# Transformer layer: mixer branches, squared-ReLU MLP and RMS norms, split-precision matmuls

A Trainium2 kernel in Tile, and a series of changes to it. Each change is traced through the code, then its result is given.

The kernel holds 1024 tokens by 1024 channels on chip and runs nearly every large product as three matmuls over high and low parts that ScalarE and VectorE split off. Attention runs over four pairs of heads and eight query blocks each, while generators in `fillq` (next pair's projections, convolution branch, deferred group norms) are advanced between the blocks by `fill` and finished by `drain`. The branch outputs are split into `mixed`, multiplied by `wo`, added to `x`, normalized, transposed into `n2` and passed through the MLP in blocks of two hidden chunks. Most large buffers share the tags "N" (16 slots), "QK" (6), "QC" (2) and "VY" (10) of pool `L`, and small pools and PSUM banks serve the rest. Tile derives all semaphores from the accesses; a tile waits for a slot of its tag until an earlier tile's last reader has finished.

## The inputs

The reference program's inputs, by name, type and shape:

~~~text
x: float32 [1, 1024, 1024]
mix_norm_g: float32 [1, 1024]
w_in: float32 [1, 1024, 2816]
rel_bias: float32 [1, 8, 257]
conv_w: float32 [1, 3, 256]
sg_ln_g: float32 [1, 256]
sg_ln_b: float32 [1, 256]
sg_w: float32 [1, 4, 128, 128]
sg_b: float32 [1, 4, 128]
group_norm_g: float32 [1, 1024]
w_out: float32 [1, 1024, 1024]
mlp_norm_g: float32 [1, 1024]
w_up: float32 [1, 1024, 4096]
w_down: float32 [1, 4096, 1024]
final_norm_g: float32 [1024]
~~~

## The kernel

This version passes the check below.

~~~python
from contextlib import ExitStack
import concourse.bass as bass
import concourse.tile as tile
from concourse import mybir
from concourse._compat import with_exitstack
from concourse.masks import make_identity
F32 = mybir.dt.float32
F32R = mybir.dt.float32r
AF = mybir.ActivationFunctionType
ALU = mybir.AluOpType
AX = mybir.AxisListType
PSUM = bass.MemoryType.PSUM
P = 128
T = 1024
D = 1024
NT = T // P
NK = D // P
HD = 64
NH = 8
CLIP = 128
EPS = 1e-6
NEG = -1e30
HALF = 512
C_V, C_BG, C_CG, C_XH, C_SU = 1024, 1536, 1792, 2048, 2304
NF = 4096 // P
TUNE = {"rate": [[2] * 16, [2] * 16, [2] * 16, [3] * 16], "a": 1, "pool": 0, "defer": 1, "drain": 1}
@with_exitstack
def trunk(ctx, tc, x, mix_g, w_in, rb_rev, conv_w, sg_ln_g, sg_ln_b, sg_w, sg_b,
          gn_g, w_out, mlp_g, w_up, w_down, fin_g, out):
    nc = tc.nc
    V, A, G, PE = nc.vector, nc.scalar, nc.gpsimd, nc.tensor
    load = nc.sync.dma_start
    const = ctx.enter_context(tc.tile_pool(name="const", bufs=1))
    W = ctx.enter_context(tc.tile_pool(name="W", bufs=2))
    L = ctx.enter_context(tc.tile_pool(name="L", bufs=1))
    sm = ctx.enter_context(tc.tile_pool(name="sm", bufs=8))
    SLOTS = {"N": 16, "QK": 6, "QC": 2, "VY": 10}
    def big(tag, shape, dt, name):
        return L.tile(shape, dt, tag=tag, bufs=SLOTS[tag], name=name)
    def raw_tile(shape, name):
        return W.tile(shape, F32, tag="wr", bufs=3, name=name)
    def split(raw, hi, lo):
        A.activation(hi, raw, AF.Copy)
        V.tensor_tensor(lo, raw, hi.bitcast(F32), op=ALU.subtract)
    def split_bg(raw, hi, lo):
        A.activation(hi, raw, AF.Copy)
        (G if TUNE["pool"] else V).tensor_tensor(lo, raw, hi.bitcast(F32), op=ALU.subtract)
    def load_w(src, name, raw=None, split=split):
        if raw is None:
            raw = raw_tile([P, NK, P], f"wr_{name}")
        load(raw, src.rearrange("(k p) m -> p k m", p=P))
        hi = W.tile([P, NK, P], F32R, tag="wh", name=f"wh_{name}")
        lo = W.tile([P, NK, P], F32R, tag="wl", name=f"wl_{name}")
        split(raw, hi, lo)
        return hi, lo
    def mm3(ps, sh, sl, mh, ml, start, stop):
        PE.matmul(ps, lhsT=sh, rhs=mh, start=start, stop=False)
        PE.matmul(ps, lhsT=sh, rhs=ml, start=False, stop=False)
        PE.matmul(ps, lhsT=sl, rhs=mh, start=False, stop=stop)
    ident = const.tile([P, P], F32, name="ident")
    make_identity(nc, ident)
    eps_t = const.tile([P, 1], F32, name="eps_t")
    G.memset(eps_t, EPS)
    mhalf = const.tile([P, 16], F32, name="mhalf")
    G.memset(mhalf, -0.5)
    cols = const.tile([P, 20], F32, name="cols")
    gneg = const.tile([P, 8], F32, name="gneg")
    ones = const.tile([P, P], F32R, name="ones")
    dram = ctx.enter_context(tc.tile_pool(name="dram", bufs=1, space=bass.MemoryType.DRAM))
    toep = dram.tile([NH, P, 384], F32, name="toep")
    def rstd_of(ss, n, scale):
        ms = sm.tile([P, 16], F32, tag="ms", name="ms")
        V.tensor_scalar(ms[:, :n], ss, scale, EPS, op0=ALU.mult, op1=ALU.add)
        r = sm.tile([P, 16], F32, tag="rs", name="rs")
        G.tensor_tensor(r[:, :n], ms[:, :n], mhalf[:, :n], op=ALU.pow)
        return r[:, :n]
    def rms_rows(src, g_bc, dst):
        ss = sm.tile([P, 1], F32, tag="ss", name="ss")
        A.activation(dst, src, AF.Square, accum_out=ss)
        r = rstd_of(ss, 1, 1.0 / D)
        V.scalar_tensor_tensor(dst, src, r, g_bc, op0=ALU.mult, op1=ALU.mult)
    class Rows:
        def __init__(self, name, tags):
            self.name = name
            self.tags = tags
            self.h = {}
            self.l = {}
        def alloc(self, hf, kp):
            if (hf, kp) not in self.h:
                tag = self.tags(hf, kp)
                self.h[hf, kp] = big(tag, [P, 2, HALF], F32R, f"{self.name}h{hf}{kp}")
                self.l[hf, kp] = big(tag, [P, 2, HALF], F32R, f"{self.name}l{hf}{kp}")
        def put(self, hf, kp, sl, ps):
            h, l = self.h[hf, kp], self.l[hf, kp]
            A.activation(h[:, :, sl], ps, AF.Copy)
            V.tensor_tensor(l[:, :, sl], ps, h.bitcast(F32)[:, :, sl], op=ALU.subtract)
        def hi(self, hf, k):
            return self.h[hf, k // 2][:, k % 2, :]
        def lo(self, hf, k):
            return self.l[hf, k // 2][:, k % 2, :]
    mixed = Rows("mx", lambda hf, kp: "QK" if kp == 3 or (hf, kp) == (0, 0) else "N")
    attn = ExitStack()
    AP_ = attn.enter_context(tc.tile_pool(name="att", bufs=2))
    psA = attn.enter_context(tc.tile_pool(name="psA", bufs=2, space=PSUM, reuse_waits="tile"))
    ring = {"tags": ["acc"], "i": 0}
    def acc_tile(name, tag=None):
        if tag is None:
            ring["i"] += 1
            tag = ring["tags"][ring["i"] % len(ring["tags"])]
        return psA.tile([P, 1024 if tag == "S" else HALF], F32, tag=tag, bufs=2,
                        name=name)[:, :HALF]
    def tmp(name, dt=F32, m=HALF):
        return AP_.tile([P, HALF], dt, tag="tmp", bufs=4, name=name)[:, :m]
    def wide(name):
        return psA.tile([P, 1024], F32, tag="S", bufs=2, name=name)
    n = Rows("n", lambda hf, kp: "N")
    v2 = {}
    gmix = big("VY", [P, D], F32, "gmix")
    def load_moving(c0, m, name, place):
        kk = 1024 // m
        out_ = []
        for j in range(NK // kk):
            raw = raw_tile([P, kk, m], f"wr_{name}{j}")
            load(raw, w_in[j * kk * P:(j + 1) * kk * P, c0:c0 + m].rearrange("(k p) m -> p k m", p=P))
            hi, lo = place(j, kk, m)
            split(raw, hi, lo)
            out_ += [(hi[:, i, :], lo[:, i, :]) for i in range(kk)]
        return out_
    def place_w(name):
        return lambda j, kk, m: (W.tile([P, kk, m], F32R, tag="wh", name=f"{name}h{j}"),
                                 W.tile([P, kk, m], F32R, tag="wl", name=f"{name}l{j}"))
    def place_v(j, kk, m):
        if j == 3:
            return place_w("wv")(j, kk, m)
        return [big("QK", [P, kk, m], F32R, f"wv{a}{j}") for a in "hl"]
    def token_proj(t, ws, m, name):
        hf, sl = t // 4, slice((t % 4) * P, (t % 4 + 1) * P)
        ps = acc_tile(name)[:, :m]
        for k in range(NK):
            mm3(ps, n.hi(hf, k)[:, sl], n.lo(hf, k)[:, sl], ws[k][0], ws[k][1],
                k == 0, k == NK - 1)
        return ps
    ring["tags"] = ["acc", "PT", "acc"]
    vf = []
    for t in range(NT):
        hf, sl = t // 4, slice((t % 4) * P, (t % 4 + 1) * P)
        for kp in range(4):
            n.alloc(hf, kp)
        xt = raw_tile([P, D], f"x{t}")
        load(xt, x[t * P:(t + 1) * P, :])
        if t == 0:
            load(gmix, mix_g.partition_broadcast(P))
        xn = big("VY", [P, D], F32, f"xn{t}")
        rms_rows(xt, gmix, xn)
        ps = wide(f"xT{t}").rearrange("p (k m) -> p k m", k=NK)
        for k in range(NK):
            PE.transpose(ps[:, k, :], xn[:, k * P:(k + 1) * P], ident)
        for kp in range(4):
            n.put(hf, kp, sl, ps[:, 2 * kp:2 * kp + 2, :])
        if t == 0:
            wv = load_moving(C_V, 512, "wv", place_v)
            vf = [big("VY", [P, NT, P], F32, f"vf{p}") for p in range(4)]
        ps = token_proj(t, wv, 512, f"v{t}")
        for p in range(4):
            A.activation(vf[p][:, t, :], ps[:, p * P:(p + 1) * P], AF.Copy)
    def expand_v(p):
        v4 = vf[p].rearrange("p t (h e) -> p t h e", h=2)
        for hf in range(2):
            v2[p, hf] = big("VY", [P, 4, 2, P], F32R, f"v2{p}{hf}")
            for j in range(2):
                src = v4[:, 4 * hf:4 * hf + 4, j]
                dst = v2[p, hf][:, :, j]
                A.activation(dst[:, :, 0:HD], src, AF.Copy)
                V.tensor_tensor(dst[:, :, HD:P], src, dst.bitcast(F32)[:, :, 0:HD], op=ALU.subtract)
    rows = tmp("rows", m=P)
    load(rows[0:8, :], gn_g.rearrange("(c p) -> c p", p=P))
    load(rows[8:14, :], conv_w.rearrange("j (c p) -> (j c) p", p=P))
    load(rows[14:18, :], sg_b)
    ps = acc_tile("colsT")
    PE.transpose(ps[:, 0:18], rows[0:18, :], ident[0:18, 0:18])
    V.tensor_copy(cols[:, 0:18], ps[:, 0:18])
    V.tensor_scalar(gneg, ps[:, 0:8], -0.5, None, op0=ALU.mult)
    gcol = cols[:, 0:8]
    tmpc = tmp("tmpc", m=P)
    G.memset(tmpc, 0.0)
    G.memset(tmpc[0:64, 0:64], 1.0 / HD)
    G.memset(tmpc[64:128, 64:128], 1.0 / HD)
    V.tensor_copy(ones, tmpc)
    sel = tmp("sel8", m=P)
    G.memset(sel, 1.0)
    for j in range(2):
        v = sel[0:8, j * HD:(j + 1) * HD]
        G.affine_select(out=v, in_=v, pattern=[[0, HD]], compare_op=ALU.is_ge, fill=0.0,
                        base=-4 * j, channel_multiplier=1)
        G.affine_select(out=v, in_=v, pattern=[[0, HD]], compare_op=ALU.is_ge, fill=0.0,
                        base=4 * j + 3, channel_multiplier=-1)
    sel8 = AP_.tile([8, P], F32R, tag="sel8", bufs=1, name="sel8")
    V.tensor_copy(sel8, sel[0:8, :])
    mask8 = AP_.tile([8, 4], F32, tag="mask8", bufs=1, name="mask8")
    V.tensor_tensor(mask8, ident[0:8, 0:4], ident[0:8, 4:8], op=ALU.add)
    tmpd = tmp("tmpd", m=P)
    G.memset(tmpd, 0.0)
    G.memset(tmpd[0:1, 64:128], 1.0)
    crow = AP_.tile([P, P], F32R, tag="crow", bufs=1, name="crow")
    V.tensor_copy(crow, tmpd)
    tmpe = tmp("tmpe", m=64)
    G.memset(tmpe, NEG)
    cneg = AP_.tile([P, 64], F32R, tag="cneg", bufs=1, name="cneg")
    V.tensor_copy(cneg, tmpe)
    for h2 in range(4):
        rbt = raw_tile([P, 2, 257], f"rbt{h2}")
        load(rbt, rb_rev[2 * h2:2 * h2 + 2, :].partition_broadcast(P))
        vt = big("VY", [P, 2, 384], F32, f"vt{h2}")
        G.memset(vt, 0.0)
        for j in range(2):
            V.tensor_scalar(vt[:, j, 127:384], rbt[:, j, :], rbt[:, j, 0:1], None, op0=ALU.subtract)
        load(toep[2 * h2:2 * h2 + 2].rearrange("h p i -> p h i"), vt)
    def bias_tile(h):
        b = AP_.tile([P, 256], F32, tag="bias", name=f"bias{h}")
        flat = toep[h].rearrange("p i -> (p i)")
        load(b, flat[127:127 + P * 383].rearrange("(p i) -> p i", i=383)[:, 0:256])
        G.memset(b[0:64, 192:256], NEG)
        return b
    def chan_proj(hf, w, name):
        ps = acc_tile(name)
        for k in range(NK):
            mm3(ps, w[0][:, k, :], w[1][:, k, :], n.hi(hf, k), n.lo(hf, k), k == 0, k == NK - 1)
            yield
        return ps
    fillq = []
    def fill(cnt):
        while cnt > 0 and fillq:
            try:
                next(fillq[0])
                cnt -= 1
            except StopIteration:
                fillq.pop(0)
    def drain():
        fill(1 << 30)
    def qk_proj(p, res):
        for nm, c0, sc in (("k", 512, 1.0), ("q", 0, 0.125)):
            c = big("QC", [P, T], F32, f"{nm}c{p}")
            w = load_w(w_in[:, c0 + p * P:c0 + (p + 1) * P], f"{nm}{p}",
                       raw=c.rearrange("p (k m) -> p k m", k=NK), split=split_bg if p else split)
            for hf in range(2):
                ps = yield from chan_proj(hf, w, f"{nm}{p}{hf}")
                A.activation(c[:, hf * HALF:(hf + 1) * HALF], ps, AF.Copy, scale=sc)
            res.append(c)
    def expand(p, j, kc, qc):
        a, b = slice(j * HD, (j + 1) * HD), slice((1 - j) * HD, (2 - j) * HD)
        kh = big("QK", [P, T], F32R, f"kh{p}{j}")
        kl = big("QK", [P, T], F32R, f"kl{p}{j}")
        q2 = big("QK", [P, T], F32R, f"q{p}{j}")
        A.activation(kh[a, :], kc[a, :], AF.Copy)
        load(kh.bitcast(F32)[b, :], kh.bitcast(F32)[a, :])
        V.tensor_tensor(kl[a, :], kc[a, :], kh.bitcast(F32)[a, :], op=ALU.subtract)
        load(kl.bitcast(F32)[b, :], kl.bitcast(F32)[a, :])
        A.activation(q2[a, :], qc[a, :], AF.Copy)
        V.tensor_tensor(q2[b, :], qc[a, :], q2.bitcast(F32)[a, :], op=ALU.subtract)
        return q2, kh, kl
    def group_norm(y, c, nm, lsum=None):
        ps = acc_tile(f"ms{nm}")
        if lsum is not None:
            l2 = sm.tile([P, 8], F32, tag="l2", bufs=2, name=f"l2{nm}")
            V.scalar_tensor_tensor(l2, lsum, EPS, lsum, op0=ALU.mult, op1=ALU.mult)
            pt = psA.tile([P, HALF], F32, tag="PT", bufs=2, name=f"lT{nm}")
            PE.transpose(pt[0:8, 0:P], l2, ident)
            l3 = tmp(f"l3{nm}")[0:8]
            V.tensor_tensor(l3.rearrange("p (a m) -> p a m", m=P),
                            pt[0:8, 0:P].unsqueeze(1).to_broadcast([8, 4, P]),
                            mask8.unsqueeze(2).to_broadcast([8, 4, P]), op=ALU.mult)
            lh, ll = tmp(f"lh{nm}", F32R)[0:8], tmp(f"ll{nm}", F32R)[0:8]
            split(l3, lh, ll)
            yield
            PE.matmul(ps, lhsT=sel8, rhs=lh, start=True, stop=False)
            PE.matmul(ps, lhsT=sel8, rhs=ll, start=False, stop=False)
        sqh = tmp(f"sqh{nm}", F32R)
        A.activation(sqh, y, AF.Square)
        sq = tmp(f"sq{nm}")
        A.activation(sq, y, AF.Square)
        sql = tmp(f"sql{nm}", F32R)
        V.tensor_tensor(sql, sq, sqh.bitcast(F32), op=ALU.subtract)
        yield
        PE.matmul(ps, lhsT=ones, rhs=sqh, start=lsum is None, stop=False)
        PE.matmul(ps, lhsT=ones, rhs=sql, start=False, stop=True)
        eps = EPS if lsum is None else 0.0
        y0 = tmp(f"y0{nm}")
        A.activation(y0, ps, AF.Ln, bias=eps_t if lsum is None else 0.0)
        A.activation(y0, y0, AF.Exp, scale=-0.5)
        yield
        a = tmp(f"ra{nm}")
        A.activation(a, y0, AF.Square)
        V.scalar_tensor_tensor(a, ps, eps, a, op0=ALU.add, op1=ALU.mult)
        V.scalar_tensor_tensor(a, a, -3.0, y0, op0=ALU.add, op1=ALU.mult)
        yield
        V.scalar_tensor_tensor(y, a, gneg[:, c:c + 1], y, op0=ALU.mult, op1=ALU.mult)
    ya = {}
    def attention(p, j, q2, kh, kl, rate, lsum):
        bias = bias_tile(2 * p + j)
        if j == 0:
            ya[p] = big("VY", [P, T], F32, f"ya{p}")
        y = ya[p]
        for hf in range(2):
            if j == 0:
                lsum[hf] = sm.tile([P, 8], F32, tag="lsum", bufs=4, name=f"lsum{p}{hf}")
            for tb in (4 * hf, 4 * hf + 2):
                pth = AP_.tile([P, 1280], F32R, tag="pth", bufs=2, name=f"pth{p}{tb}{j}")
                ptl = AP_.tile([P, 1280], F32R, tag="ptl", bufs=2, name=f"ptl{p}{tb}{j}")
                for t in (tb, tb + 1):
                    nm = f"{p}{j}{t}"
                    tq = t - tb
                    kb0 = max(0, t - 4)
                    nb = t - kb0 + 1
                    nfar = max(0, t - 1 - kb0)
                    lo = 512 - P * nfar
                    nlo = 512 if t else 640
                    qs = q2[:, t * P:(t + 1) * P]
                    s = wide(f"s{nm}")
                    if nfar:
                        ks = slice(kb0 * P, (t - 1) * P)
                        PE.matmul(s[:, lo:512], lhsT=qs, rhs=kh[:, ks], start=True, stop=False)
                        PE.matmul(s[:, lo:512], lhsT=qs, rhs=kl[:, ks], start=False, stop=(t < 4))
                        if t >= 4:
                            PE.matmul(s[:, lo:lo + 64], lhsT=crow, rhs=cneg, start=False, stop=True)
                    ks = slice((t - 1) * P if t else 0, (t + 1) * P)
                    PE.matmul(s[:, nlo:768], lhsT=qs, rhs=kh[:, ks], start=True, stop=False)
                    PE.matmul(s[:, nlo:768], lhsT=qs, rhs=kl[:, ks], start=False, stop=True)
                    u = j * 8 + t
                    fill(rate[u] - min(rate[u], TUNE["a"]))
                    st = sm.tile([P, 4], F32, tag="st", name=f"st{nm}")
                    V.tensor_tensor_reduce(out=s[:, nlo:768], in0=s[:, nlo:768], in1=bias[:, nlo - 512:256],
                                           op0=ALU.add, op1=ALU.max, scale=1.0, scalar=NEG, accum_out=st[:, 0:1])
                    if nfar:
                        V.tensor_reduce(st[:, 1:2], s[:, lo:512], axis=AX.X, op=ALU.max)
                        V.tensor_scalar(st[:, 2:3], st[:, 0:1], st[:, 1:2], -1.0, op0=ALU.max, op1=ALU.mult)
                    else:
                        lo = nlo
                        V.tensor_scalar(st[:, 2:3], st[:, 0:1], -1.0, None, op0=ALU.mult)
                    w = 768 - lo
                    pr = AP_.tile([P, 640], F32, tag="P", bufs=3, name=f"pr{nm}")
                    lc = 4 * j + t % 4
                    A.activation(pr[:, :w], s[:, lo:768], AF.Exp, bias=st[:, 2:3],
                                 accum_out=lsum[hf][:, lc:lc + 1])
                    for d0, d1 in ((0, min(nb, 4)), (4, nb)):
                        if d1 <= d0:
                            continue
                        pt = psA.tile([P, HALF], F32, tag="PT", bufs=2, name=f"pt{nm}{d0}")
                        for d in range(d0, d1):
                            b = nb - 1 - d
                            PE.transpose(pt[:, (d - d0) * P:(d - d0 + 1) * P], pr[:, b * P:(b + 1) * P], ident)
                        src = pt[:, 0:(d1 - d0) * P].rearrange("p (d m) -> p d m", m=P)
                        dh = pth.rearrange("p (d m) -> p d m", m=256)[:, d0:d1, tq * P:(tq + 1) * P]
                        dl = ptl.rearrange("p (d m) -> p d m", m=256)[:, d0:d1, tq * P:(tq + 1) * P]
                        A.activation(dh, src, AF.Copy)
                        V.tensor_tensor(dl, src, dh.bitcast(F32), op=ALU.subtract)
                    fill(min(rate[u], TUNE["a"]))
                av = acc_tile(f"av{p}{tb}{j}", "PT")
                kbs = [tb] + [kb for kb in range(max(0, tb - 4), tb)] + [tb + 1]
                for i, kb in enumerate(kbs):
                    d0 = max(0, tb - kb)
                    q0 = max(0, kb - tb)
                    off, cnt = d0 * 256 + q0 * P, min(2, 5 - d0) - q0
                    col = q0 * P
                    lhs = v2[p, kb // 4][:, kb % 4, j, :]
                    for ph, pt in ((0, pth), (1, ptl)):
                        if cnt == 2:
                            base = min(off, 512)
                            rhs = pt[:, base:base + 768].rearrange("p (i c) -> p i c", c=384)
                            rhs = rhs[:, :, off - base:off - base + P]
                        else:
                            rhs = pt[:, off:off + P].unsqueeze(1)
                        dst = av[:, col:col + cnt * P].rearrange("p (i c) -> p i c", c=P)
                        PE.matmul(dst, lhsT=lhs, rhs=rhs, start=(i == 0 and ph == 0),
                                  stop=(i == len(kbs) - 1 and ph == 1))
                ol = tmp(f"ol{p}{tb}{j}", m=256)[0:HD]
                A.activation(ol, av[HD:P, 0:256], AF.Copy)
                V.tensor_tensor(y[j * HD:(j + 1) * HD, tb * P:(tb + 2) * P], av[0:HD, 0:256], ol, op=ALU.add)
            if j == 1:
                gn = group_norm(y[:, hf * HALF:(hf + 1) * HALF], p, f"a{p}{hf}", lsum[hf])
                if TUNE["defer"] and p < 3:
                    fillq.append(gn)
                else:
                    list(gn)
    def split_mixed(c, hf, y):
        mixed.alloc(hf, c // 2)
        split(y, mixed.hi(hf, c), mixed.lo(hf, c))
    zs = {}
    def conv_c(cc):
        zs[cc] = raw_tile([P, T], f"z{cc}")
        w = load_w(w_in[:, C_CG + cc * P:C_CG + (cc + 1) * P], f"cg{cc}", split=split_bg)
        for hf in range(2):
            ps = yield from chan_proj(hf, w, f"cg{cc}{hf}")
            A.activation(zs[cc][:, hf * HALF:(hf + 1) * HALF], ps, AF.Copy)
    def conv_x(cc):
        z = zs[cc]
        w = load_w(w_in[:, C_XH + cc * P:C_XH + (cc + 1) * P], f"xh{cc}", split=split_bg)
        for hf in range(2):
            ps = yield from chan_proj(hf, w, f"xh{cc}{hf}")
            sl = slice(hf * HALF, (hf + 1) * HALF)
            V.tensor_tensor(z[:, sl], ps, z[:, sl], op=ALU.mult)
    def conv_g(cc):
        z = zs[cc]
        y = big("VY", [P, T], F32, f"yb{cc}")
        yb[cc] = y
        wj = [cols[:, 8 + 2 * j + cc:9 + 2 * j + cc] for j in range(3)]
        A.activation(y, z, AF.Copy, scale=wj[2])
        V.scalar_tensor_tensor(y[:, 1:T], z[:, 0:T - 1], wj[1], y[:, 1:T], op0=ALU.mult, op1=ALU.add)
        V.scalar_tensor_tensor(y[:, 2:T], z[:, 0:T - 2], wj[0], y[:, 2:T], op0=ALU.mult, op1=ALU.add)
        w = load_w(w_in[:, C_BG + cc * P:C_BG + (cc + 1) * P], f"bg{cc}", split=split_bg)
        for hf in range(2):
            ps = yield from chan_proj(hf, w, f"bg{cc}{hf}")
            sl = slice(hf * HALF, (hf + 1) * HALF)
            V.tensor_tensor(y[:, sl], ps, y[:, sl], op=ALU.mult)
            yield from group_norm(y[:, sl], 4 + cc, f"b{cc}{hf}")
    def sgu(u, between):
        sgw = raw_tile([P, 4, P], "sgw")
        load(sgw, sg_w.rearrange("g t s -> t g s"))
        ps = acc_tile("sgwT")
        for g in range(4):
            PE.transpose(ps[:, g * P:(g + 1) * P], sgw[:, g, :], ident)
        wsT = tmp("wsT").rearrange("p (g t) -> p g t", g=4)
        A.activation(wsT, ps.rearrange("p (g t) -> p g t", g=4), AF.Copy)
        G.affine_select(out=wsT, in_=wsT, pattern=[[0, 4], [1, P]], compare_op=ALU.is_ge,
                        fill=0.0, base=0, channel_multiplier=-1)
        wsh, wsl = [AP_.tile([P, 4, P], F32R, tag="P", bufs=3, name=f"wsT{a}") for a in "hl"]
        split(wsT, wsh, wsl)
        lnr = raw_tile([P, 2, 256], "lnr")
        load(lnr[:, 0, :], sg_ln_g.partition_broadcast(P))
        load(lnr[:, 1, :], sg_ln_b.partition_broadcast(P))
        ln = AP_.tile([P, 2, 256], F32, tag="P", bufs=3, name="ln")
        V.tensor_copy(ln, lnr)
        ws = load_moving(C_SU + 256, 256, "ws", lambda j, kk, m: [
            AP_.tile([P, 5, 256], F32R, tag=t_, bufs=2, name=f"ws{t_}{j}")[:, 0:kk] for t_ in ("pth", "ptl")])
        vh = [big("VY", [P, 2, NT, HD], F32R, f"vh{i}") for i in range(2)]
        vl = [big("VY", [P, 2, NT, HD], F32R, f"vl{i}") for i in range(2)]
        for t in range(NT):
            ps = token_proj(t, ws, 256, f"sv{t}")
            gv = tmp(f"gv{t}", m=256)
            A.activation(gv, ps, AF.Gelu)
            bs = sm.tile([P, 6], F32, tag="bs", name="bs")
            V.bn_stats(bs, gv)
            mv = sm.tile([P, 2], F32, tag="mv", name="mv")
            V.bn_aggr(mv, bs)
            r = rstd_of(mv[:, 1:2], 1, 1.0)
            V.tensor_scalar(gv, gv, mv[:, 0:1], r, op0=ALU.subtract, op1=ALU.mult)
            V.tensor_tensor(gv, gv, ln[:, 0], op=ALU.mult)
            V.tensor_tensor(gv, gv, ln[:, 1], op=ALU.add)
            g4 = gv.rearrange("p (i g e) -> p i g e", i=2, g=2)
            for i in range(2):
                split(g4[:, i], vh[i][:, :, t, :], vl[i][:, :, t, :])
        ws = load_moving(C_SU, 256, "wu", place_w("wu"))
        u += [big("VY", [P, 4, 256], F32, f"u{i}") for i in range(2)]
        for t in range(NT):
            ps = token_proj(t, ws, 256, f"su{t}")
            A.activation(u[t // 4][:, t % 4, :], ps, AF.Gelu)
        tc.keep_in_program_order(A.preload_act_table_set("natural_log_exp_and_others"))
        between()
        for g in range(4):
            ps = acc_tile(f"sg{g}")
            i, j = g // 2, g % 2
            mm3(ps, wsh[:, g, :], wsl[:, g, :], vh[i][:, j].rearrange("p a b -> p (a b)"),
                vl[i][:, j].rearrange("p a b -> p (a b)"), True, True)
            for hf in range(2):
                us = u[hf][:, :, g * HD:(g + 1) * HD]
                pv = ps[:, hf * 256:(hf + 1) * 256].rearrange("p (a b) -> p a b", b=HD)
                V.scalar_tensor_tensor(us, pv, cols[:, 14 + g:15 + g], us, op0=ALU.add, op1=ALU.mult)
    def sgu_norm(u):
        for hf in range(2):
            u3 = u[hf].rearrange("p a (g e) -> p (a g) e", e=HD)
            ss = sm.tile([P, 16], F32, tag="ss16", name="ss16")
            for i in range(2):
                sq = tmp(f"sqc{hf}{i}").rearrange("p (a e) -> p a e", e=HD)
                A.activation(sq, u3[:, 8 * i:8 * i + 8], AF.Square)
                V.tensor_reduce(ss[:, 8 * i:8 * i + 8], sq, axis=AX.X, op=ALU.add)
            r = rstd_of(ss, 16, 1.0 / HD)
            for _ in range(12):
                yield
            V.tensor_tensor(u3, u3, r.unsqueeze(2).to_broadcast([P, 16, HD]), op=ALU.mult)
    def sgu_rows(u):
        for hf in range(2):
            mixed.alloc(hf, 3)
            for cc in range(2):
                ps = acc_tile(f"uT{hf}{cc}")
                for a in range(4):
                    PE.transpose(ps[:, a * P:(a + 1) * P], u[hf][:, a, cc * P:(cc + 1) * P], ident)
                c = 6 + cc
                A.activation(mixed.hi(hf, c), ps, AF.Copy, scale=gcol[:, c:c + 1])
                V.scalar_tensor_tensor(mixed.lo(hf, c), ps, gcol[:, c:c + 1], mixed.hi(hf, c).bitcast(F32),
                                       op0=ALU.mult, op1=ALU.subtract)
    ring["tags"] = ["acc", "S", "PT", "acc", "S"]
    qk = []
    fillq.append(qk_proj(0, qk))
    drain()
    u, heads = [], []
    def between():
        heads.extend(expand(0, j, *qk) for j in range(2))
        expand_v(0)
    sgu(u, between)
    ring["tags"] = ["acc"]
    yb = {}
    def prepare(p, got):
        qk = []
        yield from qk_proj(p, qk)
        got.append(expand(p, 0, *qk))
        yield
        got.append(expand(p, 1, *qk))
        expand_v(p)
        yield
    pieces = ((conv_c(0),), (conv_x(0), sgu_norm(u)), (conv_c(1),), (conv_x(1), conv_g(0), conv_g(1)))
    for p in range(4):
        nxt = []
        if p < 3:
            fillq.append(prepare(p + 1, nxt))
        fillq.extend(pieces[p])
        lsum = {}
        for j in range(2):
            attention(p, j, *heads[j], TUNE["rate"][p], lsum)
        if p < 3 and TUNE["drain"]:
            drain()
        while p < 3 and len(nxt) < 2:
            fill(1)
        heads = nxt
    ring["tags"] = ["acc", "S", "PT", "S", "acc"]
    drain()
    sgu_rows(u)
    for hf in range(2):
        for p in range(4):
            split_mixed(p, hf, ya[p][:, hf * HALF:(hf + 1) * HALF])
        for cc in range(2):
            split_mixed(4 + cc, hf, yb[cc][:, hf * HALF:(hf + 1) * HALF])
    attn.close()
    M = ctx.enter_context(tc.tile_pool(name="mlp", bufs=2, reuse_waits="tile"))
    psB = ctx.enter_context(tc.tile_pool(name="psB", bufs=6, space=PSUM, reuse_waits="tile"))
    def bank(name):
        return psB.tile([P, HALF], F32, tag="b", name=name)
    corder = [0, 1, 6, 7, 2, 3, 4, 5]
    wo = {}
    for c in corder:
        raw = raw_tile([P, D], f"wr_o{c}")
        load(raw, w_out[c * P:(c + 1) * P, :])
        tag = "QC" if c == 0 else "VY" if c in (1, 2, 6, 7) else "N"
        hi = big(tag, [P, D], F32R, f"woh{c}")
        lo = big(tag, [P, D], F32R, f"wol{c}")
        split(raw, hi, lo)
        wo[c] = (hi, lo)
    h = {}
    n2 = Rows("m", lambda hf, kp: "N" if kp > 1 else "QC" if (hf, kp) == (1, 1) else "QK")
    gmlp = raw_tile([P, D], "gmlp")
    load(gmlp, mlp_g.partition_broadcast(P))
    for hf in range(2):
        for ch in range(2):
            cs = slice(ch * HALF, (ch + 1) * HALF)
            ps = [bank(f"o{hf}{ch}{a}") for a in range(4)]
            for i, c in enumerate(corder):
                for a in range(4):
                    sl = slice(a * P, (a + 1) * P)
                    mm3(ps[a], mixed.hi(hf, c)[:, sl], mixed.lo(hf, c)[:, sl],
                        wo[c][0][:, cs], wo[c][1][:, cs], i == 0, i == NK - 1)
            for a in range(4):
                t = 4 * hf + a
                if ch == 0:
                    h[t] = M.tile([P, D], F32, tag="H", bufs=8, name=f"h{t}")
                xr = raw_tile([P, HALF], f"xr{t}{ch}")
                load(xr, x[t * P:(t + 1) * P, cs])
                V.tensor_tensor(h[t][:, cs], ps[a], xr, op=ALU.add)
        for kp in range(4):
            n2.alloc(hf, kp)
        for a in range(4):
            t = 4 * hf + a
            sl = slice(a * P, (a + 1) * P)
            xn = big("VY", [P, D], F32, f"xn2{t}")
            rms_rows(h[t], gmlp, xn)
            for kq in range(2):
                ps = psB.tile([P, HALF], F32, tag="t", bufs=2, name=f"hT{t}{kq}").rearrange("p (k m) -> p k m", k=4)
                for k in range(4):
                    PE.transpose(ps[:, k, :], xn[:, (kq * 4 + k) * P:(kq * 4 + k + 1) * P], ident)
                for kp in range(2):
                    n2.put(hf, kq * 2 + kp, sl, ps[:, 2 * kp:2 * kp + 2, :])
    hid = {}
    def up(f):
        w = load_w(w_up[:, f * P:(f + 1) * P], f"u{f}")
        hh = big("N", [P, T], F32R, f"hh{f}")
        hl = big("N", [P, T], F32R, f"hl{f}")
        hid[f] = (hh, hl)
        for hf in range(2):
            sl = slice(hf * HALF, (hf + 1) * HALF)
            ps = bank(f"u{f}{hf}")
            for k in range(NK):
                mm3(ps, w[0][:, k, :], w[1][:, k, :], n2.hi(hf, k), n2.lo(hf, k), k == 0, k == NK - 1)
            r = M.tile([P, HALF], F32, tag="relu", name=f"r{f}{hf}")
            A.activation(r, ps, AF.Relu)
            A.activation(hh[:, sl], r, AF.Square)
            A.activation(r, r, AF.Square)
            V.tensor_tensor(hl[:, sl], r, hh.bitcast(F32)[:, sl], op=ALU.subtract)
    def load_down(f):
        raw = raw_tile([P, D], f"wr_d{f}")
        load(raw, w_down[f * P:(f + 1) * P, :])
        hi = big("VY", [P, D], F32R, f"wdh{f}")
        lo = big("VY", [P, D], F32R, f"wdl{f}")
        split(raw, hi, lo)
        return hi, lo
    def down_mm(ps, f, t, wd, cs, start, stop):
        sl = slice(t * P, (t + 1) * P)
        mm3(ps, hid[f][0][:, sl], hid[f][1][:, sl], wd[0][:, cs], wd[1][:, cs], start, stop)
    def down(fs, last):
        wd = {f: load_down(f) for f in fs}
        if not last:
            for hf in range(2):
                for ch in range(2):
                    cs = slice(ch * HALF, (ch + 1) * HALF)
                    ps = [bank(f"d{fs[0]}{hf}{ch}{a}") for a in range(4)]
                    for f in fs:
                        for a in range(4):
                            down_mm(ps[a], f, 4 * hf + a, wd[f], cs, f == fs[0], f == fs[-1])
                    for a in range(4):
                        t = 4 * hf + a
                        V.tensor_tensor(h[t][:, cs], ps[a], h[t][:, cs], op=ALU.add)
            return
        gfin = raw_tile([P, D], "gfin")
        load(gfin, fin_g.partition_broadcast(P))
        for t in range(NT):
            for ch in range(2):
                cs = slice(ch * HALF, (ch + 1) * HALF)
                ps = bank(f"d{fs[0]}{t}{ch}")
                for f in fs:
                    down_mm(ps, f, t, wd[f], cs, f == fs[0], f == fs[-1])
                V.tensor_tensor(h[t][:, cs], ps, h[t][:, cs], op=ALU.add)
            o = big("VY", [P, D], F32, f"o{t}")
            rms_rows(h[t], gfin, o)
            load(out[t * P:(t + 1) * P, :], o)
    FB = 2
    nbk = NF // FB
    for f in range(FB):
        up(f)
    for b in range(nbk):
        fs = [b * FB + i for i in range(FB)]
        if b + 1 < nbk:
            up((b + 1) * FB)
        down(fs, b == nbk - 1)
        if b + 1 < nbk:
            for i in range(1, FB):
                up((b + 1) * FB + i)
_INS = ["x", "mix_norm_g", "w_in", "rel_bias", "conv_w", "sg_ln_g", "sg_ln_b", "sg_w", "sg_b",
        "group_norm_g", "w_out", "mlp_norm_g", "w_up", "w_down", "final_norm_g"]
def kernel(**inputs):
    import numpy as np
    import concourse.bacc as bacc
    from concourse.bass_utils import run_bass_kernel_spmd
    nc = bacc.Bacc("TRN2", target_bir_lowering=False, num_devices=1)
    arrays, args = {}, []
    for name in _INS:
        a = np.asarray(inputs[name])
        if name != "final_norm_g":
            a = a[0]
        if name == "rel_bias":
            a = a[:, ::-1]
        a = np.ascontiguousarray(a)
        arrays[f"in_{name}"] = a
        args.append(nc.dram_tensor(f"in_{name}", a.shape, mybir.dt.from_np(a.dtype), kind="ExternalInput").ap())
    args.append(nc.dram_tensor("out_y", (T, D), F32, kind="ExternalOutput").ap())
    with tile.TileContext(nc) as tc:
        trunk(tc, *args)
    r = run_bass_kernel_spmd(nc, [arrays], core_ids=[0])
    return np.asarray(r.results[0]["out_y"]).reshape(1, T, D)
~~~

## The check

Each version is built for the chip and then run in the instruction-level simulator with its race detector on. The run must end, and the outputs must be finite and agree with the reference within bounds. A version can fail by a data race (a PSUM bank conflict among them), a semaphore race, a deadlock, NaN or inf, wrong values, a read of memory that it has not written, or a refusal by the build. The simulator fills memory that was never written with NaN and refuses most reads of bytes that still belong to an earlier tile. Tile gives a tile its slot at its first write; tiles of one tag take their slots in the order in which the code first writes them, while other ready work may be reordered; a deadlock over slots is found when the kernel is built.

## Change 1, to the kernel above

~~~diff
--- before.py
+++ after.py
@@ -23,7 +23,7 @@
 HALF = 512
 C_V, C_BG, C_CG, C_XH, C_SU = 1024, 1536, 1792, 2048, 2304
 NF = 4096 // P
-TUNE = {"rate": [[2] * 16, [2] * 16, [2] * 16, [3] * 16], "a": 1, "pool": 0, "defer": 1, "drain": 1}
+TUNE = {"sp": 1, "rate": [[0] * 16, [0] * 16, [0] * 16, [2] * 16], "a": 1, "pool": 0, "defer": 1, "drain": 1}
 @with_exitstack
 def trunk(ctx, tc, x, mix_g, w_in, rb_rev, conv_w, sg_ln_g, sg_ln_b, sg_w, sg_b,
           gn_g, w_out, mlp_g, w_up, w_down, fin_g, out):
@@ -98,7 +98,7 @@
             return self.h[hf, k // 2][:, k % 2, :]
         def lo(self, hf, k):
             return self.l[hf, k // 2][:, k % 2, :]
-    mixed = Rows("mx", lambda hf, kp: "QK" if kp == 3 or (hf, kp) == (0, 0) else "N")
+    mixed = Rows("mx", lambda hf, kp: "QK" if kp == 3 else "QC" if (hf, kp) == (0, 0) else "VY" if hf else "N")
     attn = ExitStack()
     AP_ = attn.enter_context(tc.tile_pool(name="att", bufs=2))
     psA = attn.enter_context(tc.tile_pool(name="psA", bufs=2, space=PSUM, reuse_waits="tile"))
@@ -464,7 +464,7 @@
                 us = u[hf][:, :, g * HD:(g + 1) * HD]
                 pv = ps[:, hf * 256:(hf + 1) * 256].rearrange("p (a b) -> p a b", b=HD)
                 V.scalar_tensor_tensor(us, pv, cols[:, 14 + g:15 + g], us, op0=ALU.add, op1=ALU.mult)
-    def sgu_norm(u):
+    def sgu_stat(u, rs):
         for hf in range(2):
             u3 = u[hf].rearrange("p a (g e) -> p (a g) e", e=HD)
             ss = sm.tile([P, 16], F32, tag="ss16", name="ss16")
@@ -472,10 +472,13 @@
                 sq = tmp(f"sqc{hf}{i}").rearrange("p (a e) -> p a e", e=HD)
                 A.activation(sq, u3[:, 8 * i:8 * i + 8], AF.Square)
                 V.tensor_reduce(ss[:, 8 * i:8 * i + 8], sq, axis=AX.X, op=ALU.add)
-            r = rstd_of(ss, 16, 1.0 / HD)
-            for _ in range(12):
                 yield
-            V.tensor_tensor(u3, u3, r.unsqueeze(2).to_broadcast([P, 16, HD]), op=ALU.mult)
+            rs.append(rstd_of(ss, 16, 1.0 / HD))
+    def sgu_norm(u, rs):
+        for hf in range(2):
+            u3 = u[hf].rearrange("p a (g e) -> p (a g) e", e=HD)
+            V.tensor_tensor(u3, u3, rs[hf].unsqueeze(2).to_broadcast([P, 16, HD]), op=ALU.mult)
+            yield
     def sgu_rows(u):
         for hf in range(2):
             mixed.alloc(hf, 3)
@@ -506,7 +509,8 @@
         got.append(expand(p, 1, *qk))
         expand_v(p)
         yield
-    pieces = ((conv_c(0),), (conv_x(0), sgu_norm(u)), (conv_c(1),), (conv_x(1), conv_g(0), conv_g(1)))
+    rs = []
+    pieces = ((conv_c(0),), (sgu_stat(u, rs), conv_x(0), sgu_norm(u, rs)), (conv_c(1),), (conv_x(1), conv_g(0), conv_g(1)))
     for p in range(4):
         nxt = []
         if p < 3:
@@ -520,14 +524,15 @@
         while p < 3 and len(nxt) < 2:
             fill(1)
         heads = nxt
+    def split_half(hf, ps):
+        for p in ps:
+            y = ya[p] if p < 4 else yb[p - 4]
+            split_mixed(p, hf, y[:, hf * HALF:(hf + 1) * HALF])
     ring["tags"] = ["acc", "S", "PT", "S", "acc"]
+    split_half(0, (0, 1))
     drain()
     sgu_rows(u)
-    for hf in range(2):
-        for p in range(4):
-            split_mixed(p, hf, ya[p][:, hf * HALF:(hf + 1) * HALF])
-        for cc in range(2):
-            split_mixed(4 + cc, hf, yb[cc][:, hf * HALF:(hf + 1) * HALF])
+    split_half(0, (2, 3, 4, 5))
     attn.close()
     M = ctx.enter_context(tc.tile_pool(name="mlp", bufs=2, reuse_waits="tile"))
     psB = ctx.enter_context(tc.tile_pool(name="psB", bufs=6, space=PSUM, reuse_waits="tile"))
@@ -538,7 +543,7 @@
     for c in corder:
         raw = raw_tile([P, D], f"wr_o{c}")
         load(raw, w_out[c * P:(c + 1) * P, :])
-        tag = "QC" if c == 0 else "VY" if c in (1, 2, 6, 7) else "N"
+        tag = "QK" if c == 0 else "VY" if c == 1 else "N"
         hi = big(tag, [P, D], F32R, f"woh{c}")
         lo = big(tag, [P, D], F32R, f"wol{c}")
         split(raw, hi, lo)
@@ -549,6 +554,8 @@
     load(gmlp, mlp_g.partition_broadcast(P))
     for hf in range(2):
         for ch in range(2):
+            if hf == 0 and ch == TUNE["sp"]:
+                split_half(1, range(6))
             cs = slice(ch * HALF, (ch + 1) * HALF)
             ps = [bank(f"o{hf}{ch}{a}") for a in range(4)]
             for i, c in enumerate(corder):
~~~

This change sets the fill rates to zero for the first three pairs, separates `sgu_stat` from `sgu_norm`, delays the second-half splits into the output projection, and retags `mixed` and `wo`. Two things are to be checked: whether the first-half `n2` tiles can get their "QK" slots beside `wo[0]` and `mixed` (1, 3), and whether `split_half(1, range(6))` can get its "VY" slots as `ya` is read.

"QK" has 6 slots: `mixed` (0, 3) and (1, 3) take four, `wo[0]` two. The pairs `n2` (0, 0) and (0, 1) need four. The first-half matmuls release `mixed` (0, 3), which serves (0, 0). `n2` (0, 1) then waits for `wo[0]` and `mixed` (1, 3), last read by the `hf` = 1 matmuls. Those read `mixed` and `wo` and write "b" banks that the adds into `h[t]` release; none needs `n2` or a "t" bank. They stand later in the code but are ready work, so they go ahead and free four slots, for (0, 1) and (1, 0). No circle closes.

"N" has 16 slots: once the projections have read `n`, `mixed` (0, 1) and (0, 2) take four and the six other chunks of `wo` twelve. "VY" has 10 slots. Once `sgu_rows` has read `u`, `ya` and `yb` hold six and `wo[1]` two. `split_half(1, range(6))` puts `mixed` (1, 0) in the last two. Its splits are the last reads of `ya[0]` and `ya[1]`, whose slots serve (1, 1); those of `ya[2]` and `ya[3]` serve (1, 2).

`fillq` finishes `sgu_stat` before `sgu_norm` starts, so `rs` has both entries.

Verdict: it passes the check.

Result: the version passed the check.

## Change 2, on top of change 1

~~~diff
--- before.py
+++ after.py
@@ -549,7 +549,7 @@
         split(raw, hi, lo)
         wo[c] = (hi, lo)
     h = {}
-    n2 = Rows("m", lambda hf, kp: "N" if kp > 1 else "QC" if (hf, kp) == (1, 1) else "QK")
+    n2 = Rows("m", lambda hf, kp: "N" if kp > 1 else "QC" if (hf, kp) == (0, 0) else "QK")
     gmlp = raw_tile([P, D], "gmlp")
     load(gmlp, mlp_g.partition_broadcast(P))
     for hf in range(2):
~~~

This change moves the "QC" tag in `n2` from the tile pair (1, 1) to the pair (0, 0), and (1, 1) takes "QK". Two things are to be checked: whether the two "QC" slots are free of `mixed` (0, 0) when `n2` (0, 0) is first written, and whether `n2` (0, 1), (1, 0) and (1, 1) get "QK" slots in that order without a cyclic wait.

`mixed` (0, 0) holds both "QC" slots, one tile for the high part and one for the low. Its readers are the matmuls for c = 0 and 1 with `hf` = 0, in both column halves. The first write to `n2` (0, 0) is the `n2.put` of token tile 0, which reads transposes of `h[0]`, built from both column halves. None of the matmuls that read `mixed` (0, 0) needs an `n2` tile, so they finish, both slots come free, and the write proceeds.

"QK" has 6 slots, held by `mixed` (0, 3), `mixed` (1, 3) and `wo[0]`, two each. The end of the first-half matmuls releases `mixed` (0, 3), and `n2` (0, 1) takes that pair. `n2` (1, 0) and (1, 1) are first written from `h[4]`, after the `hf` = 1 matmuls that feed it. The `hf` = 1 matmuls are the last readers of `wo[0]` and `mixed` (1, 3), need no `n2` tile, and release four slots. The first writes come in the order of the releases, 2 + 2 + 2 = 6, so no wait is cyclic.

Verdict: it passes the check.

Result: the version passed the check.

## Change 3, to the kernel above

~~~diff
--- before.py
+++ after.py
@@ -23,7 +23,7 @@
 HALF = 512
 C_V, C_BG, C_CG, C_XH, C_SU = 1024, 1536, 1792, 2048, 2304
 NF = 4096 // P
-TUNE = {"rate": [[2] * 16, [2] * 16, [2] * 16, [3] * 16], "a": 1, "pool": 0, "defer": 1, "drain": 1}
+TUNE = {"rate": [[0] * 16, [0] * 16, [0] * 16, [2] * 16], "a": 1, "pool": 0, "defer": 1, "drain": 1}
 @with_exitstack
 def trunk(ctx, tc, x, mix_g, w_in, rb_rev, conv_w, sg_ln_g, sg_ln_b, sg_w, sg_b,
           gn_g, w_out, mlp_g, w_up, w_down, fin_g, out):
~~~

This change sets the fill rate to zero for the first three pairs and to two for the last, so the queued generators advance at different points. Two things are to be checked: whether the "tmp" and "acc" slots suffice where `list(gn)` runs beside a suspended generator in the last pair, and whether `drain()` completes `prepare` and each deferred `group_norm` before `heads` and `ya` are used.

In the last pair each query block calls `fill(1)` twice. `conv_x(1)` has 16 yields and each `conv_g` 2 × (8 + 3) = 22. The first `list(gn)` comes after 12 blocks, 24 steps, with `conv_g(0)` suspended after its eighth matmul group. The second comes after 32 steps, after the fifth group of its second half. Both times the generator holds one "acc" bank and no "tmp" tile. The inline norm's `ps` takes the other "acc" slot. Its eight "tmp" tiles pass through 4 slots: `l3` ends at the split, `lh` and `ll` at the `sel8` matmuls, `sq` at the subtraction.

In pairs 0 to 2 `fill(0)` advances nothing, so `drain()` meets `prepare`, `pieces[p]` and two norms untouched. It allows `1 << 30` steps against at most 82 yields, and an entry leaves only on `StopIteration`, after its last statement. So `nxt` has two heads before `heads = nxt`, and each `ya` is normalized before `split_mixed` reads it.

Verdict: it passes the check.

Result: the version passed the check.

## Change 4, to the kernel above

~~~diff
--- before.py
+++ after.py
@@ -23,7 +23,7 @@
 HALF = 512
 C_V, C_BG, C_CG, C_XH, C_SU = 1024, 1536, 1792, 2048, 2304
 NF = 4096 // P
-TUNE = {"rate": [[2] * 16, [2] * 16, [2] * 16, [3] * 16], "a": 1, "pool": 0, "defer": 1, "drain": 1}
+TUNE = {"gy": 3, "sp": 1, "rate": [[0] * 16, [0] * 16, [0] * 16, [2] * 16], "a": 1, "pool": 0, "defer": 1, "drain": 1}
 @with_exitstack
 def trunk(ctx, tc, x, mix_g, w_in, rb_rev, conv_w, sg_ln_g, sg_ln_b, sg_w, sg_b,
           gn_g, w_out, mlp_g, w_up, w_down, fin_g, out):
~~~

This change adds the keys "gy" and "sp" to `TUNE` and sets the fill rates to zero for three pairs and two for the last. Two things are to be checked: whether everything queued in `fillq` during a zero-rate pair is finished before its results are read, and whether the last pair's inline `group_norm` can get "tmp" and "acc" slots at the new suspension points of `conv_x` and `conv_g`.

No line of this version reads "gy" or "sp"; only the rates act. At rate 0 both calls are `fill(0)`, so a pair's queue of `prepare`, `pieces[p]` and two deferred norms waits for `drain()`, which loops until `fillq` is empty. The queue is first in, first out. Thus `conv_c(0)` has written `zs[0]` before the next pair queues `conv_x(0)`, `nxt` holds two heads before the next `attention`, and `sgu_norm` has scaled `u` before `sgu_rows`.

The last pair advances two steps per block. `conv_x(1)` uses its 16 yields in the eight blocks of `j` = 0, so both inline norms meet `conv_g(0)`: 8 yields in, then 16 yields in, five groups into its second half. At both points no norm of its own is open, so all 4 "tmp" slots serve the inline norm.

It holds one "acc" slot, a partly summed bank the second time. The inline `ps` takes the other, a different 2 KiB bank; the Trainium skill's PSUM page says that a first matmul clears written bits only in its own bank.

Verdict: it passes the check.

Result: the version passed the check.

## Change 5, to the kernel above

~~~diff
--- before.py
+++ after.py
@@ -538,7 +538,7 @@
     for c in corder:
         raw = raw_tile([P, D], f"wr_o{c}")
         load(raw, w_out[c * P:(c + 1) * P, :])
-        tag = "QC" if c == 0 else "VY" if c in (1, 2, 6, 7) else "N"
+        tag = "QK" if c == 0 else "VY" if c == 1 else "N"
         hi = big(tag, [P, D], F32R, f"woh{c}")
         lo = big(tag, [P, D], F32R, f"wol{c}")
         split(raw, hi, lo)
~~~

This change retags the output weights: `wo[0]` moves from "QC" to "QK", and chunks 2, 6 and 7 move from "VY" to "N". Two things are to be checked: whether the six "QK" slots can hold `wo[0]` together with the `mixed` tiles its matmuls need, and whether the sixteen "N" slots can serve six weight chunks beside the `mixed` tiles still to be read.

`sgu_rows` allocates `mixed` (0, 3) and (1, 3), and `split_mixed` then allocates (0, 0): two tiles each, so all 6 "QK" slots are held when the loop over `corder` begins. The first chunk there is 0, and the split of `wr_o0` must write `woh0` into a seventh. `mixed` (0, 0) is released only after the matmuls for c = 0 and 1. `mixed` (0, 3) and (1, 3) are read for c = 6 and 7, in sums whose opening matmul at `i == 0` reads `wo[0]`. So the split waits for a slot, the slot for matmuls, and the matmuls for `woh0`. The circle is closed.

"N" holds ten `mixed` tiles, and chunks 6, 7 and 2 add six: 16. Chunk 3 finds none, since those `mixed` tiles are also released only by the output projection; this second fault comes later in `corder`. `wr_o0`, `wr_o3` and `wr_o4` stay unsplit in the 3 "wr" slots, so the load of `wr_o5` waits too. The build ends in a deadlock.

Verdict: it deadlocks.

Result: the version deadlocked.

~~~text
DeadlockException: Deadlock detected!
Tile woh0_4328 (needed by I-4330, InstActivation from kernel.py::43) is waiting for a slot of tag 'QK' of pool 'L' (bufs=6); all of that tag's slots are held by mxh00_4282, mxh03_4250, mxh13_4266, mxl00_4283, mxl03_4251, mxl13_4267.
Tile woh3_4358 (needed by I-4360, InstActivation from kernel.py::43) is waiting for a slot of tag 'N' of pool 'L' (bufs=16); all of that tag's slots are held by mxh01_4288, mxh02_4294, mxh10_4300, mxh11_4306, mxh12_4312, mxl01_4289, mxl02_4295, mxl10_4301, mxl11_4307, mxl12_4313, woh2_4352, woh6_4340, woh7_4346, wol2_4353, wol6_4341, wol7_4347.
Tile wr_o5_4368 (needed by I-4369, InstDMACopy from kernel.py::540) is waiting for a slot of tag 'wr' of pool 'W' (bufs=3); all of that tag's slots are held by wr_o0_4326, wr_o3_4356, wr_o4_4362.
[cut]
~~~
